# A change to a kernel

A Trainium2 kernel in Tile. Each change is traced through the code before it is run; then its result is given, and at the end why.

## The inputs

From the reference program:

~~~python
D_MODEL = 1024
BATCH = 1
SEQ = 1024
DEPTH = 1
N_META = 16
BLOCK = 128
MIX_WIDTH = D_MODEL
HG_HEADS = 4
HG_DK = 128
HG_DV = (MIX_WIDTH // 2) // HG_HEADS
SB_HEADS = 8
SB_DH = (MIX_WIDTH // 2) // SB_HEADS
HG_KEY = HG_HEADS * HG_DK
HG_VAL = HG_HEADS * HG_DV
SB_W = SB_HEADS * SB_DH
IN_COLS = 2 * HG_KEY + 2 * HG_VAL + 3 * SB_W
D_FF = ((8 * D_MODEL // 3 + 127) // 128) * 128
RMS_EPS = 1e-6
kernel_name = "hymba_hgrn2_stickbreaking_macaron"
_drawn_inputs = setup_inputs
def setup_inputs(seed: int = 0) -> dict:
    key = jax.random.key(seed)
    ks = jax.random.split(key, 16)
    f32 = jnp.float32
    nrm = lambda k, shape, s: jax.random.normal(k, shape, f32) * s
    gain = lambda k, shape: 1.0 + 0.02 * jax.random.normal(k, shape, f32)
    return {
        "x": jax.random.normal(ks[0], (BATCH, SEQ, D_MODEL), f32),
        "meta_tokens": nrm(ks[1], (N_META, D_MODEL), 1.0),
        "ffn1_norm": gain(ks[2], (DEPTH, D_MODEL)),
        "ffn1_w_in": nrm(ks[3], (DEPTH, D_MODEL, 2 * D_FF), D_MODEL ** -0.5),
        "ffn1_w_out": nrm(ks[4], (DEPTH, D_FF, D_MODEL), D_FF ** -0.5),
        "mix_norm": gain(ks[5], (DEPTH, D_MODEL)),
        "w_in": nrm(ks[6], (DEPTH, D_MODEL, IN_COLS), D_MODEL ** -0.5),
        "hgrn_lb_logits": nrm(ks[7], (DEPTH + 1, HG_KEY), 0.5),
        "hgrn_out_norm": gain(ks[8], (DEPTH, HG_VAL)),
        "sb_q_norm": gain(ks[9], (DEPTH, SB_DH)),
        "sb_k_norm": gain(ks[10], (DEPTH, SB_DH)),
        "w_out": nrm(ks[11], (DEPTH, MIX_WIDTH, D_MODEL), MIX_WIDTH ** -0.5),
        "ffn2_norm": gain(ks[12], (DEPTH, D_MODEL)),
        "ffn2_w_in": nrm(ks[13], (DEPTH, D_MODEL, 2 * D_FF), D_MODEL ** -0.5),
        "ffn2_w_out": nrm(ks[14], (DEPTH, D_FF, D_MODEL), D_FF ** -0.5),
    }
def setup_inputs(seed=0):
    import zlib
    import numpy as np
    out = dict(_drawn_inputs(seed))
    spreads = {}
    factors = {'meta_tokens': 3.144,
     'ffn1_norm': 5.987,
     'mix_norm': 3.866,
     'hgrn_lb_logits': 2.742,
     'hgrn_out_norm': 24.694,
     'sb_q_norm': 31.146,
     'sb_k_norm': 29.159,
     'ffn2_norm': 21.654}
    for name, (base, spread) in spreads.items():
        noise = np.random.default_rng([zlib.crc32(name.encode()), seed]).standard_normal(out[name].shape)
        drawn = base * np.exp(spread * noise) if base else spread * noise
        out[name] = __import__('jax').numpy.asarray(drawn.astype(out[name].dtype))
    for name, factor in factors.items():
        out[name] = (out[name] * factor).astype(out[name].dtype)
    return out
~~~

## The kernel

This version passes the check below. Lines that stand in the diff are not repeated here, as marked.

~~~python
# ... lines 1 to 4 stand in the diff
import concourse.tile as tile
from concourse import mybir
from concourse.bass_utils import run_bass_kernel_spmd
F32 = mybir.dt.float32
F32R = mybir.dt.float32r
BF16 = mybir.dt.bfloat16
U8 = mybir.dt.uint8
AF = mybir.ActivationFunctionType
ALU = mybir.AluOpType
PSUM = bass.MemoryType.PSUM
DRAM = bass.MemoryType.DRAM
P = 128
D = 1024
KT = D // P
SEQ = 1024
META = 16
T = META + SEQ
D_FF = 2816
EPS = 1e-6
THIRDS = [(0, 352), (352, 344), (696, 344)]
# ... lines 25 to 30 stand in the diff
        self.a, self.out = ins, out
    def pool(self, name, bufs=1, space=None, ctx=None):
        kw = {} if space is None else {"space": space}
        return (ctx or self.ctx).enter_context(
            self.tc.tile_pool(name=name, bufs=bufs, **kw)
        )
    def column(self, src, n, name):
        t = self.const.tile([P, n], F32, name=name)
        self.nc.sync.dma_start(t, src.rearrange("(k p) -> p k", p=P))
        return t
    def setup(self):
        nc, a = self.nc, self.a
        self.const = c = self.pool("const")
        self.dram = self.pool("scratch", space=DRAM)
        self.ident = c.tile([P, P], F32, name="ident")
        nc.vector.memset(self.ident, 1.0)
        nc.gpsimd.affine_select(
            out=self.ident, in_=self.ident, pattern=[[-1, P]],
            compare_op=ALU.is_equal, fill=0.0, base=0, channel_multiplier=1,
        )
        self.ones_d = c.tile([P, P], F32, name="ones_d")
        nc.vector.memset(self.ones_d, 1.0 / D)
        self.ones_v = c.tile([P, P], F32, name="ones_v")
        nc.vector.memset(self.ones_v, 1.0 / P)
        self.ones_h = c.tile([P, P], F32, name="ones_h")
        nc.vector.memset(self.ones_h, 0.0)
        for h in range(2):
            nc.vector.memset(self.ones_h[64 * h : 64 * h + 64, 64 * h : 64 * h + 64], 1.0 / 64)
        self.ident_b = c.tile([P, P], BF16, name="ident_b")
        nc.vector.tensor_copy(self.ident_b, self.ident)
        self.neg_b = c.tile([P, P], BF16, name="neg_b")
        nc.vector.memset(self.neg_b, 0.0)
        nc.gpsimd.affine_select(
            out=self.neg_b, in_=self.neg_b, pattern=[[-1, P]],
            compare_op=ALU.is_gt, fill=NEG, base=0, channel_multiplier=1,
        )
        self.eps = c.tile([P, 1], F32, name="eps")
        nc.vector.memset(self.eps, EPS)
        self.masks = c.tile([P, len(LEVELS), P], U8, name="masks")
        sd = c.tile([P, P], F32, name="sd")
        for i, n in enumerate(LEVELS):
            nc.vector.memset(sd, 1.0)
            nb = P // (2 * n)
            v = sd.rearrange("s (b r) -> s b r", r=2 * n)
            lo = sd.rearrange("s (b h r) -> s b h r", h=2, r=n)[:, :, 0, :]
            nc.vector.memset(lo, 0.0)
            nc.gpsimd.affine_select(
                out=v, in_=v, pattern=[[-2 * n, nb], [0, 2 * n]],
                compare_op=ALU.is_ge, fill=0.0, base=0, channel_multiplier=1,
            )
            nc.gpsimd.affine_select(
                out=v, in_=v, pattern=[[2 * n, nb], [0, 2 * n]],
                compare_op=ALU.is_gt, fill=0.0, base=n, channel_multiplier=-1,
            )
            nc.vector.tensor_copy(self.masks[:, i, :], sd)
        self.g1 = self.column(a["ffn1_norm"][0], KT, "g1")
        self.gm = self.column(a["mix_norm"][0], KT, "gm")
        self.g2 = self.column(a["ffn2_norm"][0], KT, "g2")
        self.og = self.column(a["hgrn_out_norm"][0], 4, "og")
        self.qg = c.tile([P, 1], F32, name="qg")
        self.kg = c.tile([P, 1], F32, name="kg")
        for h in range(2):
            s = slice(64 * h, 64 * h + 64)
            nc.sync.dma_start(self.qg[s], a["sb_q_norm"].rearrange("a d -> d a"))
            nc.sync.dma_start(self.kg[s], a["sb_k_norm"].rearrange("a d -> d a"))
        self.qg8 = c.tile([P, 1], F32, name="qg8")
        nc.vector.tensor_scalar_mul(self.qg8, self.qg, 1.0 / 8.0)
        l0 = self.column(a["hgrn_lb_logits"][0], 4, "l0")
        l1 = self.column(a["hgrn_lb_logits"][1], 4, "l1")
        mx = c.tile([P, 4], F32, name="mx")
        nc.vector.tensor_max(mx, l0, l1)
        nc.vector.tensor_sub(l0, l0, mx)
        nc.vector.tensor_sub(l1, l1, mx)
        nc.vector.tensor_sub(mx, l0, l1)
        self.lb = c.tile([P, 4], F32, name="lb")
        self.lbc = c.tile([P, 4], F32, name="lbc")
        nc.scalar.activation(self.lb, mx, AF.Sigmoid)
        nc.scalar.activation(self.lbc, mx, AF.Sigmoid, scale=-1.0)
    def weights(self, name, raw, split, ctx):
        self.wp = self.pool(name, ctx=ctx)
        self.raw_bufs, self.w_bufs = raw, split
    def split_w(self, view):
        nc = self.nc
        n = int(np.prod(view.shape[1:]))
        raw = self.wp.tile([P, n], F32, tag="raw", name="raw", bufs=self.raw_bufs)
        if len(view.shape) == 3:
            nc.sync.dma_start(raw.rearrange("p (k f) -> p k f", k=view.shape[1]), view)
        else:
            nc.sync.dma_start(raw, view)
        hi = self.wp.tile([P, n], F32R, tag="wh", name="wh", bufs=self.w_bufs)
        nc.scalar.copy(hi, raw)
        lo = self.wp.tile([P, n], F32R, tag="wl", name="wl", bufs=self.w_bufs)
        nc.vector.tensor_sub(lo, raw, hi.bitcast(F32))
# ... lines 124 to 140 stand in the diff
        acc = pool.tile([P, n], F32, tag="nacc", name="nacc", bufs=2)
        nc.scalar.activation(acc, hT[:, 0, c0 : c0 + n], AF.Square)
        for k in range(1, KT):
            sq = pool.tile([P, n], F32, tag="nsq", name="nsq", bufs=2)
            nc.scalar.activation(sq, hT[:, k, c0 : c0 + n], AF.Square)
            nc.vector.tensor_add(acc, acc, sq)
        ps = pps.tile([P, n], F32, tag=tag, name="nps")
        nc.tensor.matmul(ps, self.ones_d, acc, start=True, stop=True)
        r = pool.tile([P, n], F32, tag="nr", name="nr", bufs=2)
        nc.scalar.activation(r, ps, AF.Sqrt, bias=self.eps)
        nc.vector.reciprocal(r, r)
        for k in range(KT):
            t = pool.tile([P, n], F32, tag="nsq", name="nt", bufs=2)
            nc.vector.scalar_tensor_tensor(
                t, hT[:, k, c0 : c0 + n], gain[:, k : k + 1], r, ALU.mult, ALU.mult
            )
            nc.scalar.copy(xh[:, k, c0 : c0 + n], t)
            nc.gpsimd.tensor_sub(xl[:, k, c0 : c0 + n], t, xh[:, k, c0 : c0 + n].bitcast(F32))
    def ffn(self, hT, xh, xl, w_in, w_out, chunks, act, pin, pout, after_chunk, last_group=4):
        nc = self.nc
        nft = D_FF // P
        groups, f = [], 0
        while f < nft - last_group:
            n = min(2, nft - last_group - f)
            groups.append(list(range(f, f + n)))
            f += n
        groups.append(list(range(f, nft)))
        ring = {}
        def stage_in(ft):
            wg = self.col_tile(w_in, ft * P)
            wu = self.col_tile(w_in, D_FF + ft * P)
            for ci, (c0, n) in enumerate(chunks):
                g = pin.tile([P, n], F32, tag="in", name="g")
                self.product(g, wg, xh, xl, c0, n)
                u = pin.tile([P, n], F32, tag="in", name="u")
                self.product(u, wu, xh, xl, c0, n)
                sg = act.tile([P, n], F32, tag="sg", name="sg", bufs=2)
                nc.scalar.activation(sg, g, AF.Silu)
                nc.vector.tensor_mul(sg, sg, u)
                ah = act.tile([P, n], F32R, tag=f"ah{ci}", name="ah", bufs=self.act_bufs)
                nc.scalar.copy(ah, sg)
                al = act.tile([P, n], F32R, tag=f"al{ci}", name="al", bufs=self.act_bufs)
                nc.gpsimd.tensor_sub(al, sg, ah.bitcast(F32))
                ring[ft, ci] = ah, al
        def stage_out(group, last):
            ws = [self.split_w(w_out[ft * P : (ft + 1) * P, :]) for ft in group]
            for ci, (c0, n) in enumerate(chunks):
                for m in range(KT):
                    s = slice(m * P, (m + 1) * P)
                    o = pout.tile([P, n], F32, tag="out", name="o")
                    for i, ft in enumerate(group):
                        (wh, wl), (ah, al) = ws[i], ring[ft, ci]
                        end = i == len(group) - 1
                        nc.tensor.matmul(o, wh[:, s], ah, start=i == 0, stop=False)
                        nc.tensor.matmul(o, wl[:, s], ah, start=False, stop=False)
                        nc.tensor.matmul(o, wh[:, s], al, start=False, stop=end)
                    h = hT[:, m, c0 : c0 + n]
                    nc.vector.scalar_tensor_tensor(h, o, 0.5, h, ALU.mult, ALU.add)
                if last:
                    after_chunk(c0, n)
        pending = None
        for gi, group in enumerate(groups):
            for j, ft in enumerate(group):
                stage_in(ft)
                if j == 0 and pending is not None:
                    stage_out(pending, False)
                    pending = None
            pending = group
        stage_out(pending, True)
    def load_x(self, hT, pool, pps):
        nc, a = self.nc, self.a
        x, meta = a["x"][0], a["meta_tokens"]
        for c0, n in THIRDS:
            for r0 in range(c0, c0 + n, P):
                m = min(P, c0 + n - r0)
                row = pool.tile([P, D], F32, tag="row", name="row", bufs=2)
                if r0 == 0:
                    nc.sync.dma_start(row[:META], meta)
                    nc.scalar.dma_start(row[META:m], x[: m - META])
                else:
                    nc.sync.dma_start(row[:m], x[r0 - META : r0 - META + m])
                for q in range(2):
                    ps = pps.tile([P, 4, P], F32, tag="out", name="xps")
                    for k in range(4):
                        s = (4 * q + k) * P
                        nc.tensor.transpose(ps[:, k, :m], row[:m, s : s + P], self.ident[:m, :m])
                    dst = hT[:, 4 * q : 4 * q + 4, r0 : r0 + m]
                    if q == 0:
                        nc.scalar.copy(dst, ps[:, :, :m])
                    else:
                        nc.vector.tensor_copy(dst, ps[:, :, :m])
    def store_out(self, hT, pool, pps, c0, n):
        nc = self.nc
        for r0 in range(c0, c0 + n, P):
            for q in range(2):
                row = pool.tile([P, 512], F32, tag="nsq", name="orow", bufs=2)
                ps = pps.tile([P, 4, P], F32, tag="in", name="yps")
                for k in range(4):
                    nc.tensor.transpose(ps[:, k, :], hT[:, 4 * q + k, r0 : r0 + P], self.ident)
                dst = row.rearrange("p (k c) -> p k c", k=4)
                if q == 0:
                    nc.scalar.copy(dst, ps)
                else:
                    nc.vector.tensor_copy(dst, ps)
# ... lines 245 to 255 stand in the diff
        nc.vector.reciprocal(r, r)
        return r
    def project(self, xh, xl, col, chunks, use):
# ... lines 259 to 266 stand in the diff
        nc.tensor.transpose(ps[:META, :], vT[:, :META], self.ident)
        evac(ps, None)
        for q in range(2):
            ps = self.ptr.tile([P, 4, P], F32, tag="tr", name="vps4")
            for j in range(4):
# ... lines 272 to 282 stand in the diff
            nc.scalar.activation(KB[:, s], ps, AF.Sigmoid, scale=-1.0)
            nc.vector.tensor_scalar(
# ... lines 285 to 300 stand in the diff
            if q is None:
                nc.vector.tensor_copy(vm, ps[:META, :])
# ... lines 303 to 308 stand in the diff
                ps = self.pz.tile([P, 4, P], F32, tag="z", name="lvl")
                for j in range(4):
                    c = 4 * half + j
                    nc.tensor.matmul(
                        ps[:, j, :], KB[:, META + c * P : META + (c + 1) * P],
                        QA[:, c * P : (c + 1) * P], start=True, stop=True,
                    )
                if i is None:
                    m = self.ident.unsqueeze(1).broadcast_to([P, 4, P])
                    nc.vector.tensor_mul(attn[half], ps, m)
                else:
                    m = self.masks[:, i, :].unsqueeze(1).broadcast_to([P, 4, P])
# ... lines 321 to 326 stand in the diff
            if n <= 8:
                kb = KB.rearrange("p (b h r) -> p b h r", h=2, r=n)
                tk = tn[:, : T // n].rearrange("p (b h) -> p b h", h=2)
            else:
                kb = KB[:, META:].rearrange("p (b h r) -> p b h r", h=2, r=n)
                tk = tn[:, 1 : 1 + SEQ // n].rearrange("p (b h) -> p b h", h=2)
# ... lines 333 to 340 stand in the diff
            o = 0 if n <= 8 else 1
# ... lines 342 to 347 stand in the diff
        kms = pool.tile([META, P], F32, tag="kms", name="kms")
        nc.vector.tensor_copy(kms, km[:META, :])
        kn = pool.tile([P, 8, P], F32, tag="F", name="kn")
        for q in range(2):
            ps = self.ptr.tile([P, 4, P], F32, tag="tr", name="knp")
            for j in range(4):
# ... lines 354 to 359 stand in the diff
        nc.vector.tensor_copy(S[:, 0, :], ps)
        for q in range(2):
            ps = self.ptr.tile([P, 4, P], F32, tag="tr", name="up")
            js = [j for j in range(4) if 4 * q + j < 7]
            for j in js:
                c = 4 * q + j
                nc.tensor.matmul(ps[:, j, :], kn[:, c, :], vr[:, c, :], start=True, stop=True)
            for j in js:
                c = 4 * q + j
                nc.vector.scalar_tensor_tensor(
# ... lines 370 to 376 stand in the diff
                c = 4 * half + j
                nc.tensor.matmul(
                    ps[:, j, :], S[:, c, :], QA[:, c * P : (c + 1) * P], start=True, stop=False
                )
                nc.tensor.matmul(
# ... lines 382 to 400 stand in the diff
        lo = pool.tile([P, 512], F32R, tag="olo", name="olo", bufs=2)
        nc.scalar.copy(hi, t)
        nc.vector.tensor_sub(lo, t, hi.bitcast(F32))
        s = slice(512 * half, 512 * half + 512)
        nc.sync.dma_start(oD[k, :, 0, s], hi.bitcast(F32))
# ... lines 406 to 429 stand in the diff
            src = ps.unsqueeze(1) if q is None else ps
            hi = pool.tile([P, nj, P], F32R, tag="ohi", name="vhi", bufs=2)
            lo = pool.tile([P, nj, P], F32R, tag="olo", name="vlo", bufs=2)
            nc.scalar.copy(hi[:m], src[:m])
# ... lines 434 to 481 stand in the diff
            nc.gpsimd.memset(keep[:, nk : nk + 1], 1.0)
            q = qs[:, (bq + bi) * P : (bq + bi + 1) * P]
            for s0 in range(0, nk, size):
                n = min(size, nk - s0)
                z = self.pz.tile([P, n], F32, tag="z", name="z")
                last = s0 + n == nk
                nc.tensor.matmul(z, q, ks[0][:, s0 : s0 + n], start=True, stop=False)
                nc.tensor.matmul(z, q, ks[1][:, s0 : s0 + n], start=False, stop=not last)
                if last:
                    nc.tensor.matmul(
                        z[:, n - P :], self.ident_b, self.neg_b, start=False, stop=True
                    )
                nc.scalar.activation(keep[:, s0 : s0 + n], z, AF.Sigmoid, scale=-1.0)
                nc.scalar.activation(sig[:, s0 : s0 + n], z, AF.Sigmoid)
            kv = keep[:, 1 : nk + 1][:, ::-1]
            nc.vector.tensor_tensor_scan(
# ... lines 498 to 504 stand in the diff
                for j, (s0, m) in enumerate(grp):
                    nc.tensor.transpose(ps[:m, j, :], sig[:, s0 : s0 + m], self.ident)
                spans = [(0, 1, META), (1, len(grp), P)] if g0 == 0 else [(0, len(grp), P)]
                for j0, j1, m in spans:
                    d = wh[:m, g0 + j0 : g0 + j1, bi * P : (bi + 1) * P]
                    nc.scalar.copy(d, ps[:m, j0:j1, :])
                    nc.vector.tensor_sub(
                        wl[:m, g0 + j0 : g0 + j1, bi * P : (bi + 1) * P],
                        ps[:m, j0:j1, :], d.bitcast(F32),
                    )
        return wh, wl
    def sb_values(self, acc, v, wt, b0):
        nc = self.nc
        passes = [(0, 0), (1, 0), (0, 1)]
        for j in range(b0 + 3):
            m = META if j == 0 else P
            c = slice(128, 256) if j == b0 + 2 else slice(0, 256)
            for i, (a, b) in enumerate(passes):
                nc.tensor.matmul(
# ... lines 524 to 542 stand in the diff
                self.a["w_out"][0][k0 * P : (k0 + 4) * P, m * P : (m + 1) * P]
                .rearrange("(k p) f -> p k f", p=P)
            )
            ps = self.pproj.tile([P, n], F32, tag="proj", name="wo")
            self.product(ps, w, oT[0], oT[1], 0, n)
            h = hT[:, m, c0 : c0 + n]
            if k0 == 0:
                res = pool.tile([P, 512], F32, tag="res", name="res", bufs=2)
                nc.sync.dma_start(res, hD[m, :, c0 : c0 + n])
# ... lines 552 to 557 stand in the diff
        self.setup()
        hD = self.dram.tile([KT, P, T], F32, name="hD")
        qD = self.dram.tile([4, P, 2, SEQ], F32, name="qD")
        kD = self.dram.tile([4, P, 2, T], F32, name="kD")
        vD = self.dram.tile([4, P, 2, 9, P], F32, name="vD")
        oD = self.dram.tile([8, P, 2, SEQ], F32, name="oD")
        with ExitStack() as c0:
            with ExitStack() as c1:
                px = self.pool("xhat1", ctx=c1)
                xh = px.tile([P, KT, T], F32R, name="xh")
                xl = px.tile([P, KT, T], F32R, name="xl")
                with ExitStack() as c2:
                    self.weights("w1", 3, 5, c2)
                    ph = self.pool("h1", ctx=c2)
                    act = self.pool("act1", ctx=c2)
                    pin = self.pool("pin1", 4, PSUM, c2)
                    pout = self.pool("pout1", 4, PSUM, c2)
                    hT = ph.tile([P, KT, T], F32, name="hT")
                    with ExitStack() as c3:
                        rows = self.pool("rows", ctx=c3)
                        self.load_x(hT, rows, pout)
                    for t0, n in THIRDS:
                        self.norm_chunk(hT, self.g1, xh, xl, t0, n, act, pout, "out")
                    def done(t0, n):
                        for k in range(KT):
                            nc.scalar.dma_start(hD[k, :, t0 : t0 + n], hT[:, k, t0 : t0 + n])
                        self.norm_chunk(hT, self.gm, xh, xl, t0, n, act, pin, "in")
                    self.ffn(hT, xh, xl, a["ffn1_w_in"][0], a["ffn1_w_out"][0], THIRDS, act,
                             pin, pout, done)
                self.pproj = self.pool("pproj", 3, PSUM, c0)
# ... lines 588 to 622 stand in the diff
            xl = px.tile([P, KT, T], F32R, name="xl2")
            act = self.pool("act2", ctx=c1)
            pin = self.pool("pin2", 4, PSUM, c1)
            pout = self.pool("pout2", 4, PSUM, c1)
            for c0, n in HALVES:
                self.norm_chunk(hT, self.g2, xh, xl, c0, n, act, pout, "out")
            self.ffn(hT, xh, xl, a["ffn2_w_in"][0], a["ffn2_w_out"][0], HALVES, act, pin, pout,
                     lambda c0, n: self.store_out(hT, act, pin, c0, n))
NAMES = [
    "x", "meta_tokens", "ffn1_norm", "ffn1_w_in", "ffn1_w_out", "mix_norm", "w_in",
    "hgrn_lb_logits", "hgrn_out_norm", "sb_q_norm", "sb_k_norm", "w_out",
    "ffn2_norm", "ffn2_w_in", "ffn2_w_out",
]
def kernel(**inputs):
    nc = _bacc.Bacc("TRN2", target_bir_lowering=False, num_devices=1)
    arrays = {n: np.ascontiguousarray(inputs[n]) for n in NAMES}
    ins = {
        n: nc.dram_tensor(
            f"in_{n}_dram", v.shape, mybir.dt.from_np(v.dtype), kind="ExternalInput"
        ).ap()
        for n, v in arrays.items()
    }
    out = nc.dram_tensor("out_0_dram", (1, SEQ, D), F32, kind="ExternalOutput").ap()
    with tile.TileContext(nc) as tc, ExitStack() as ctx:
        Block(tc, ctx, ins, out).run()
    res = run_bass_kernel_spmd(nc, [{f"in_{n}_dram": v for n, v in arrays.items()}], core_ids=[0])
    return res.results[0]["out_0_dram"]
~~~

## The check

Each version is built for the chip and then run in the instruction-level simulator with its race detector on. The run must end, and the outputs must be finite and agree with the reference within bounds. A version can fail by a data race, a semaphore race, a deadlock, NaN or inf, wrong values, a read of memory that it has not written, or a refusal by the build. The simulator fills memory that was never written with NaN and refuses most reads of bytes that still belong to an earlier tile. Tile gives a tile its slot at its first write; tiles of one tag take their slots in the order in which the code first writes them, while other ready work may be reordered; a deadlock over slots is found when the kernel is built.

## Change 1, to the kernel above

~~~diff
--- before.py
+++ after.py
@@ -1,4 +1,5 @@
 from contextlib import ExitStack
+from itertools import chain
 import numpy as np
 import concourse.bacc as _bacc
 import concourse.bass as bass
@@ -25,6 +26,9 @@
 HALVES = [(META, 512), (META + 512, 512)]
 LEVELS = [1, 2, 4, 8, 16, 32, 64]
 NEG = -1e30
+def drain(gen):
+    for _ in gen:
+        pass
 class Block:
     def __init__(self, tc, ctx, ins, out):
         self.tc, self.nc, self.ctx = tc, tc.nc, ctx
@@ -124,17 +128,17 @@
         return hi, lo
     def col_tile(self, w, col):
         return self.split_w(w[:, col : col + P].rearrange("(k p) f -> p k f", p=P))
-    def product(self, ps, w, xh, xl, c0, n, stop=True, start=True):
+    def product(self, ps, w, xh, xl, c0, n, ks=None):
         nc = self.nc
         wh, wl = w
         nk = xh.shape[1]
-        for k in range(nk):
+        for k in ks or range(nk):
             s = slice(k * P, (k + 1) * P)
             xs = xh[:, k, c0 : c0 + n]
-            nc.tensor.matmul(ps, wh[:, s], xs, start=start and k == 0, stop=False)
+            nc.tensor.matmul(ps, wh[:, s], xs, start=k == 0, stop=False)
             nc.tensor.matmul(ps, wl[:, s], xs, start=False, stop=False)
             nc.tensor.matmul(
-                ps, wh[:, s], xl[:, k, c0 : c0 + n], start=False, stop=stop and k == nk - 1
+                ps, wh[:, s], xl[:, k, c0 : c0 + n], start=False, stop=k == nk - 1
             )
     def norm_chunk(self, hT, gain, xh, xl, c0, n, pool, pps, tag):
         nc = self.nc
@@ -245,11 +249,13 @@
                 nc.sync.dma_start(
                     self.out[0, r0 - META : r0 - META + P, 512 * q : 512 * q + 512], row
                 )
-    def rstd(self, pool, pps, tag, src, ones, n):
-        nc = self.nc
+    def square(self, pool, src, n):
         sq = pool.tile([P, n], F32, tag="rsq", name="rsq", bufs=2)
-        nc.scalar.activation(sq, src, AF.Square)
-        ps = pps.tile([P, n], F32, tag=tag, name="rps")
+        self.nc.scalar.activation(sq, src, AF.Square)
+        return sq
+    def rstd(self, pool, sq, ones, n):
+        nc = self.nc
+        ps = self.pz.tile([P, n], F32, tag="z", name="rps")
         nc.tensor.matmul(ps, ones, sq, start=True, stop=True)
         r = pool.tile([P, n], F32, tag="rr", name="rr", bufs=2)
         nc.scalar.activation(r, ps, AF.Sqrt, bias=self.eps)
@@ -259,8 +265,12 @@
         w = self.col_tile(self.a["w_in"][0], col)
         for ci, (c0, n) in enumerate(chunks):
             ps = self.pproj.tile([P, n], F32, tag="proj", name="proj")
-            self.product(ps, w, xh, xl, c0, n)
+            for part in range(2):
+                self.product(ps, w, xh, xl, c0, n, range(4 * part, 4 * part + 4))
+                if part == 0:
+                    yield
             use(ps, ci, c0, n)
+            yield
     def natural(self, vT, evac):
         nc = self.nc
         ps = self.ptr.tile([P, P], F32, tag="tr", name="vps")
@@ -272,11 +282,13 @@
                 s = META + (4 * q + j) * P
                 nc.tensor.transpose(ps[:, j, :], vT[:, s : s + P], self.ident)
             evac(ps, q)
-    def hgrn_head(self, h, xh, xl, pool, oD):
+    def hgrn_project(self, h, xh, xl, pool):
         nc = self.nc
         QA = pool.tile([P, SEQ], F32, tag="QA", name="QA")
         KB = pool.tile([P, T], F32, tag="KB", name="KB")
         F = pool.tile([P, T], F32, tag="F", name="F")
+        vT = pool.tile([P, T], F32, tag="vT", name="vT")
+        self.hg = QA, KB, F, vT
         def use_f(ps, ci, c0, n):
             s = slice(c0, c0 + n)
             nc.scalar.activation(F[:, s], ps, AF.Sigmoid)
@@ -285,16 +297,18 @@
                 F[:, s], F[:, s], self.lbc[:, h : h + 1], self.lb[:, h : h + 1], ALU.mult, ALU.add
             )
             nc.vector.tensor_scalar_mul(KB[:, s], KB[:, s], self.lbc[:, h : h + 1])
-        self.project(xh, xl, 512 + P * h, THIRDS, use_f)
         def use_q(ps, ci, c0, n):
             t = QA[:, c0 - META : c0 - META + n]
             nc.scalar.activation(t, ps, AF.Sigmoid)
             nc.vector.tensor_mul(t, t, ps)
-        self.project(xh, xl, P * h, HALVES, use_q)
-        vT = pool.tile([P, T], F32, tag="vT", name="vT")
         def use_v(ps, ci, c0, n):
             nc.scalar.copy(vT[:, c0 : c0 + n], ps)
-        self.project(xh, xl, 1024 + P * h, THIRDS, use_v)
+        yield from self.project(xh, xl, 1024 + P * h, THIRDS, use_v)
+        yield from self.project(xh, xl, 512 + P * h, THIRDS, use_f)
+        yield from self.project(xh, xl, P * h, HALVES, use_q)
+    def hgrn_attend(self, h, pool):
+        nc = self.nc
+        QA, KB, F, vT = self.hg
         vm = pool.tile([META, P], F32, tag="vm", name="vm")
         vr = pool.tile([P, 8, P], F32, tag="vr", name="vr")
         def evac_v(ps, q):
@@ -303,6 +317,7 @@
             else:
                 nc.scalar.copy(vr[:, 4 * q : 4 * q + 4, :], ps)
         self.natural(vT, evac_v)
+        yield
         attn = [pool.tile([P, 4, P], F32, tag=f"attn{i}", name="attn") for i in range(2)]
         def level(i):
             for half in range(2):
@@ -321,6 +336,7 @@
                     nc.vector.copy_predicated(attn[half], m, ps)
         level(None)
         nc.gpsimd.tensor_mul(QA, QA, F[:, META:])
+        yield
         tn = F
         for i, n in enumerate(LEVELS):
             level(i)
@@ -333,8 +349,10 @@
             nb = kb.shape[1]
             qa = QA.rearrange("p (b h r) -> p b h r", h=2, r=n)
             nq = qa.shape[1]
-            tq = tk[:, nb - nq :, 0:1].broadcast_to([P, nq, n])
-            nc.gpsimd.tensor_mul(qa[:, :, 1, :], qa[:, :, 1, :], tq)
+            nc.gpsimd.tensor_mul(
+                qa[:, :, 1, :], qa[:, :, 1, :],
+                tk[:, nb - nq :, 0:1].broadcast_to([P, nq, n]),
+            )
             nc.vector.tensor_mul(
                 kb[:, :, 0, :], kb[:, :, 0, :], tk[:, :, 1:2].broadcast_to([P, nb, n])
             )
@@ -342,6 +360,7 @@
             nt = pool.tile([P, nb + o], F32, tag=f"T{n}", name="Tn")
             nc.vector.tensor_mul(nt[:, o : o + nb], tk[:, :, 0], tk[:, :, 1])
             tn = nt
+            yield
         dec = tn
         km = self.ptr.tile([P, P], F32, tag="tr", name="km")
         nc.tensor.transpose(km[:META, :], KB[:, :META], self.ident)
@@ -354,6 +373,7 @@
                 s = META + (4 * q + j) * P
                 nc.tensor.transpose(ps[:, j, :], KB[:, s : s + P], self.ident)
             nc.scalar.copy(kn[:, 4 * q : 4 * q + 4, :], ps)
+        yield
         S = pool.tile([P, 8, P], F32, tag="vT", name="S")
         ps = self.ptr.tile([P, P], F32, tag="tr", name="s0")
         nc.tensor.matmul(ps, kms, vm, start=True, stop=True)
@@ -370,7 +390,8 @@
                     S[:, c + 1, :], S[:, c, :], dec[:, 1 + c : 2 + c], ps[:, j, :],
                     ALU.mult, ALU.add,
                 )
-        on = []
+        yield
+        self.on = []
         for half in range(2):
             ps = self.po.tile([P, 4, P], F32, tag="o", name="op")
             for j in range(4):
@@ -382,19 +403,25 @@
                     ps[:, j, :], vr[:, c, :], attn[half][:, j, :], start=False, stop=True
                 )
             ps = ps.rearrange("p j t -> p (j t)")
-            r = self.rstd(pool, self.pz, "z", ps, self.ones_v, 512)
+            sq = self.square(pool, ps, 512)
+            yield
+            r = self.rstd(pool, sq, self.ones_v, 512)
             o = pool.tile([P, 512], F32, tag=f"on{half}", name="on")
             nc.vector.scalar_tensor_tensor(
                 o, ps, self.og[:, h : h + 1], r, ALU.mult, ALU.mult
             )
-            on.append(o)
+            self.on.append(o)
+        yield
+    def hgrn_gate(self, h, xh, xl, pool, oD):
+        nc = self.nc
+        on = self.on
         def use_g(ps, ci, c0, n):
             t = pool.tile([P, 512], F32, tag="rsq", name="gt", bufs=2)
             nc.scalar.activation(t, ps, AF.Sigmoid)
             nc.vector.tensor_mul(t, t, ps)
             nc.gpsimd.tensor_mul(t, t, on[ci])
             self.put_o(oD, h, ci, t, pool)
-        self.project(xh, xl, 1536 + P * h, HALVES, use_g)
+        yield from self.project(xh, xl, 1536 + P * h, HALVES, use_g)
     def put_o(self, oD, k, half, t, pool):
         nc = self.nc
         hi = pool.tile([P, 512], F32R, tag="ohi", name="ohi", bufs=2)
@@ -406,24 +433,25 @@
         nc.sync.dma_start(oD[k, :, 1, s], lo.bitcast(F32))
     def sb_project(self, p, xh, xl, pool, qD, kD, vD):
         nc = self.nc
+        late = []
         def use(gain, dst, off):
             def f(ps, ci, c0, n):
-                r = self.rstd(pool, self.pz, "z", ps, self.ones_h, n)
-                nc.vector.scalar_tensor_tensor(r, ps, gain, r, ALU.mult, ALU.mult)
-                hi = pool.tile([P, n], F32R, tag="ohi", name="qhi", bufs=2)
-                lo = pool.tile([P, n], F32R, tag="olo", name="qlo", bufs=2)
-                nc.scalar.copy(hi, r)
-                nc.gpsimd.tensor_sub(lo, r, hi.bitcast(F32))
-                s = slice(c0 - off, c0 - off + n)
-                nc.sync.dma_start(dst[p, :, 0, s], hi.bitcast(F32))
-                nc.sync.dma_start(dst[p, :, 1, s], lo.bitcast(F32))
+                sq = self.square(pool, ps, n)
+                def rest():
+                    r = self.rstd(pool, sq, self.ones_h, n)
+                    nc.vector.scalar_tensor_tensor(r, ps, gain, r, ALU.mult, ALU.mult)
+                    hi = pool.tile([P, n], F32R, tag="ohi", name="qhi", bufs=2)
+                    lo = pool.tile([P, n], F32R, tag="olo", name="qlo", bufs=2)
+                    nc.scalar.copy(hi, r)
+                    nc.gpsimd.tensor_sub(lo, r, hi.bitcast(F32))
+                    s = slice(c0 - off, c0 - off + n)
+                    nc.sync.dma_start(dst[p, :, 0, s], hi.bitcast(F32))
+                    nc.sync.dma_start(dst[p, :, 1, s], lo.bitcast(F32))
+                late.append(rest)
             return f
-        self.project(xh, xl, 2048 + P * p, HALVES, use(self.qg8, qD, META))
-        self.project(xh, xl, 2560 + P * p, THIRDS, use(self.kg, kD, 0))
-        vT = pool.tile([P, T], F32, tag="vT", name="vT")
+        vT = pool.tile([P, T], F32, tag="vTs", name="vTs")
         def use_v(ps, ci, c0, n):
             nc.scalar.copy(vT[:, c0 : c0 + n], ps)
-        self.project(xh, xl, 3072 + P * p, THIRDS, use_v)
         def evac_v(ps, q):
             m = META if q is None else P
             j0, nj = (0, 1) if q is None else (1 + 4 * q, 4)
@@ -434,48 +462,76 @@
             nc.vector.tensor_sub(lo[:m], src[:m], hi[:m].bitcast(F32))
             nc.sync.dma_start(vD[p, :m, 0, j0 : j0 + nj, :], hi[:m].bitcast(F32))
             nc.sync.dma_start(vD[p, :m, 1, j0 : j0 + nj, :], lo[:m].bitcast(F32))
+        def gens():
+            yield from self.project(xh, xl, 2048 + P * p, HALVES, use(self.qg8, qD, META))
+            yield from self.project(xh, xl, 2560 + P * p, THIRDS, use(self.kg, kD, 0))
+            yield from self.project(xh, xl, 3072 + P * p, THIRDS, use_v)
+        for _ in gens():
+            todo, late[:] = late[:], []
+            yield
+            for f in todo:
+                f()
+        for f in late:
+            f()
         self.natural(vT, evac_v)
-    def sb_attend(self, p, half, pool, qD, kD, vD, oD):
-        nc = self.nc
-        blocks = range(4 * half, 4 * half + 4)
-        nk = META + P * (4 * half + 4)
-        t0 = 512 * half
-        nv = 1 + 4 * half + 4
-        v = []
-        for i, nm in enumerate("hl"):
-            vt = pool.tile([P, nv, P], F32R, tag="v" + nm, name="v" + nm, bufs=self.v_bufs)
-            nc.sync.dma_start(vt.bitcast(F32)[:, 1:nv, :], vD[p, :, i, 1:nv, :])
-            nc.sync.dma_start(vt.bitcast(F32)[:META, 0, :], vD[p, :META, i, 0, :])
-            v.append(vt)
-        ot = pool.tile([P, 512], F32, tag="ot", name="ot", bufs=2)
-        for hh in range(2):
+        yield
+    def sb_attend(self, half, pool, qD, kD, vD, oD, pairs, fetch):
+        nc = self.nc
+        first = 4 * half
+        nk = META + P * (first + 4)
+        nv = 1 + first + 4
+        def load_v(p):
+            v = []
+            for i, nm in enumerate("hl"):
+                vt = fetch.tile([P, nv, P], F32R, tag="v" + nm, name="v" + nm, bufs=self.v_bufs)
+                nc.sync.dma_start(vt.bitcast(F32)[:, 1:nv, :], vD[p, :, i, 1:nv, :])
+                nc.sync.dma_start(vt.bitcast(F32)[:META, 0, :], vD[p, :META, i, 0, :])
+                v.append(vt)
+            return v
+        def load_qk(p, hh):
             rows = slice(64 * hh, 64 * hh + 64)
-            qs = pool.tile([P, 512], F32R, tag="qs", name="qs", bufs=self.k_bufs)
+            qs = fetch.tile([P, 512], F32R, tag="qs", name="qs", bufs=self.k_bufs)
             ks = [
-                pool.tile([P, nk], F32R, tag=f"ks{i}", name="ks", bufs=self.k_bufs)
+                fetch.tile([P, nk], F32R, tag=f"ks{i}", name="ks", bufs=self.k_bufs)
                 for i in range(2)
             ]
             for i in range(2):
                 part = slice(64 * i, 64 * i + 64)
-                nc.sync.dma_start(qs.bitcast(F32)[part], qD[p, rows, i, t0 : t0 + 512])
+                nc.sync.dma_start(qs.bitcast(F32)[part], qD[p, rows, i, 512 * half : 512 * half + 512])
                 for j in range(2):
                     nc.sync.dma_start(ks[j].bitcast(F32)[part, :nk], kD[p, rows, j, :nk])
-            for b0 in (blocks[0], blocks[2]):
-                wt = self.sb_weights(pool, qs, ks, b0, b0 - blocks[0], nk)
+            return qs, ks
+        jobs = [(p, hh, bq) for p in pairs for hh in range(2) for bq in (0, 2)]
+        state = {}
+        for i in range(len(jobs) + 1):
+            if i < len(jobs):
+                p, hh, bq = jobs[i]
+                if hh == 0 and bq == 0:
+                    state["v", p] = load_v(p)
+                    state["o", p] = pool.tile([P, 512], F32, tag="ot", name="ot", bufs=2)
+                if bq == 0:
+                    state["qk", p, hh] = load_qk(p, hh)
+                qs, ks = state["qk", p, hh]
+                state["w", i] = self.sb_scores(pool, qs, ks, first + bq, bq, nk)
+                yield
+            if i > 0:
+                p, hh, bq = jobs[i - 1]
+                wt = self.sb_flip(pool, state.pop(("w", i - 1)), first + bq, nk)
+                yield
                 acc = self.po.tile([P, 256], F32, tag="o", name="oacc")
-                self.sb_values(acc, v, wt, b0)
-                nc.scalar.copy(ot[rows, (b0 - blocks[0]) * P :][:, :256], acc[rows, :])
-        self.put_o(oD, 4 + p, half, ot, pool)
-    def sb_weights(self, pool, qs, ks, b0, bq, nkm):
-        nc = self.nc
-        nj = 1 + nkm // P
-        wh = pool.tile([P, nj, 256], F32R, tag="wth", name="wth", bufs=self.wt_bufs)
-        wl = pool.tile([P, nj, 256], F32R, tag="wtl", name="wtl", bufs=self.wt_bufs)
+                self.sb_values(acc, state["v", p], wt, first + bq)
+                rows = slice(64 * hh, 64 * hh + 64)
+                nc.scalar.copy(state["o", p][rows, bq * P : bq * P + 256], acc[rows, :])
+                if hh == 1 and bq == 2:
+                    self.put_o(oD, 4 + p, half, state["o", p], pool)
+                yield
+    def sb_scores(self, pool, qs, ks, b0, bq, nkm):
+        nc = self.nc
+        out = []
         for bi in range(2):
-            b = b0 + bi
-            nk = META + P * (b + 1)
-            np_ = -(-nk // 512)
-            size = -(-nk // np_)
+            nk = META + P * (b0 + bi + 1)
+            pieces = -(-nk // 512)
+            size = -(-nk // pieces)
             size += size % 2
             keep = pool.tile([P, nkm + 1], F32, tag="keep", name="keep", bufs=self.s_bufs)
             sig = pool.tile([P, nkm], F32, tag="sig", name="sig", bufs=self.s_bufs)
@@ -498,7 +554,15 @@
                 out=kv, data0=kv, data1=kv, initial=1.0, op0=ALU.mult, op1=ALU.bypass
             )
             nc.gpsimd.tensor_mul(sig[:, :nk], sig[:, :nk], keep[:, 1 : nk + 1])
-            jobs = [(0, META)] + [(META + P * j, P) for j in range(b + 1)]
+            out.append(sig)
+        return out
+    def sb_flip(self, pool, sigs, b0, nkm):
+        nc = self.nc
+        nj = 1 + nkm // P
+        wh = pool.tile([P, nj, 256], F32R, tag="wth", name="wth", bufs=self.wt_bufs)
+        wl = pool.tile([P, nj, 256], F32R, tag="wtl", name="wtl", bufs=self.wt_bufs)
+        for bi, sig in enumerate(sigs):
+            jobs = [(0, META)] + [(META + P * j, P) for j in range(b0 + bi + 1)]
             for g0 in range(0, len(jobs), 4):
                 grp = jobs[g0 : g0 + 4]
                 ps = self.ptr.tile([P, 4, P], F32, tag="tr", name="tr")
@@ -524,19 +588,16 @@
                     acc[:, c], v[a][:m, j, :], wt[b][:m, j, c],
                     start=j == 0 and i == 0, stop=j == b0 + 2 and i == 2,
                 )
-    def load_o(self, oD, k0, half, pool):
+    def mix_out(self, k0, half, oD, hD, hT, pool):
+        nc = self.nc
         oT = []
         for i in range(2):
             t = pool.tile([P, 4, 512], F32R, tag=f"oT{i}", name="oT")
-            self.nc.sync.dma_start(
+            nc.sync.dma_start(
                 t.bitcast(F32),
                 oD[k0 : k0 + 4, :, i, 512 * half : 512 * half + 512].rearrange("k p t -> p k t"),
             )
             oT.append(t)
-        return oT
-    def mix_out(self, k0, half, oD, hD, hT, pool):
-        nc = self.nc
-        oT = self.load_o(oD, k0, half, pool)
         c0, n = HALVES[half]
         for m in range(KT):
             w = self.split_w(
@@ -552,6 +613,16 @@
                 nc.vector.tensor_add(h, ps, res)
             else:
                 nc.vector.tensor_add(h, ps, h)
+            yield
+    def weave(self, main, fill, ratio):
+        due = 0.0
+        for _ in main:
+            due += ratio
+            while due >= 1.0:
+                if next(fill, self) is self:
+                    due = -1e9
+                due -= 1.0
+        return fill
     def run(self):
         nc, tc, a = self.nc, self.tc, self.a
         self.act_bufs, self.wt_bufs = 4, 2
@@ -588,35 +659,38 @@
                 self.pz = self.pool("pz", 2, PSUM, c0)
                 self.ptr = self.pool("ptr", 2, PSUM, c0)
                 self.po = self.pool("po", 1, PSUM, c0)
-                self.weights("wm", 3, 3, c1)
+                self.weights("wm", 2, 3, c1)
                 mix = self.pool("mix", ctx=c1)
                 att = self.pool("att0", ctx=c1)
                 self.v_bufs, self.k_bufs, self.s_bufs, self.wt_bufs = 1, 2, 3, 1
-                for i in range(4):
-                    self.sb_project(i, xh, xl, mix, qD, kD, vD)
-                    self.hgrn_head(i, xh, xl, mix, oD)
-                    with tc.high_priority(offset=1500):
-                        self.sb_attend(i, 0, att, qD, kD, vD, oD)
+                with tc.manual_schedule(engines={nc.tensor.engine}):
+                    drain(self.hgrn_project(0, xh, xl, mix))
+                    for i in range(4):
+                        fill = self.sb_project(i, xh, xl, mix, qD, kD, vD)
+                        self.weave(self.hgrn_attend(i, mix), fill, 1.3)
+                        drain(fill)
+                        fill = self.hgrn_gate(i, xh, xl, mix, oD)
+                        if i < 3:
+                            fill = chain(fill, self.hgrn_project(i + 1, xh, xl, mix))
+                        self.weave(self.sb_attend(0, att, qD, kD, vD, oD, [i], att), fill, 1.5)
+                        drain(fill)
+            ph = self.pool("h2")
+            hT = ph.tile([P, KT, T], F32, name="hT2")
             with ExitStack() as c1:
+                fetch = self.pool("fetch", ctx=c1)
                 att = self.pool("att1", ctx=c1)
-                ph = self.pool("h2", ctx=c1)
-                hT = ph.tile([P, KT, T], F32, name="hT2")
                 self.weights("wo", 3, 4, c1)
                 mix = self.pool("mix2", ctx=c1)
                 self.v_bufs, self.k_bufs, self.s_bufs, self.wt_bufs = 1, 2, 3, 2
-                for p in range(4):
-                    with tc.high_priority(offset=6000):
-                        self.sb_attend(p, 1, att, qD, kD, vD, oD)
-                    if p < 3:
-                        self.mix_out(*[(0, 0), (0, 1), (4, 0)][p], oD, hD, hT, mix)
-                self.mix_out(4, 1, oD, hD, hT, mix)
-                for k in range(KT):
-                    nc.sync.dma_start(hD[k, :, META:], hT[:, k, META:])
+                with tc.manual_schedule(engines={nc.tensor.engine}):
+                    fill = chain(*[self.mix_out(k0, half, oD, hD, hT, mix)
+                                   for k0, half in ((0, 0), (0, 1), (4, 0))])
+                    self.weave(
+                        self.sb_attend(1, att, qD, kD, vD, oD, range(4), fetch), fill, 0.5
+                    )
+                    drain(fill)
+                    drain(self.mix_out(4, 1, oD, hD, hT, mix))
         with ExitStack() as c1:
-            ph = self.pool("h3", ctx=c1)
-            hT = ph.tile([P, KT, T], F32, name="hT3")
-            for k in range(KT):
-                nc.sync.dma_start(hT[:, k, META:], hD[k, :, META:])
             self.weights("w2", 3, 5, c1)
             px = self.pool("xhat2", ctx=c1)
             xh = px.tile([P, KT, T], F32R, name="xh2")
~~~

### Trace

1. The hunks, in order.
- `chain` is imported and `drain(gen)` added.
- `product` takes `ks` in place of `start`/`stop`.
- `rstd` is split into `square` (tag `rsq`, 2 buffers) and `rstd` (PSUM tag `z`).
- `project` becomes a generator with two yields per chunk.
- `hgrn_head` becomes `hgrn_project`, `hgrn_attend` and `hgrn_gate`, passing `self.hg` and `self.on`; v is projected first.
- `sb_project` defers its normalisation through `late` and uses new tag `vTs`.
- `sb_attend` walks `jobs`, and `sb_weights` becomes `sb_scores` plus `sb_flip`.
- `mix_out` yields per m; `weave` is new.
- `run` lowers raw buffers to 2, puts TensorE under `manual_schedule`, and keeps `hT2` in SBUF instead of passing it through `hD`.

2. `product`. Does the split accumulate correctly? With `ks=range(0,4)`, k=0 carries `start` and nothing carries `stop`. With `range(4,8)`, nothing starts, and k=7's third matmul has `stop`. Calls without `ks` take `range(nk)`, so `mix_out` with nk=4 stops at k=3. Other groups run between the halves, but in other live tiles. The Trainium skill's PSUM page says `first_mm` clears bits over one 2 KiB bank. Separate PSUM tiles hold separate banks, so the open `proj` group keeps its bits.

3. `square`/`rstd` under the weave. Can `rsq` with 2 slots run short? In `hgrn_attend`, `sq` is written, one yield passes, then `rstd` reads it. The fill gets one or two `next` calls there. If an sb square is pending, the first call runs `f()`, whose matmul frees it, then part 0; the second call may write one new square. That is two live at most. If none is pending, two calls hold at most one `use`. `rest` runs before the next product is emitted, so `proj` with 3 buffers is never short either.

4. `late`. Is a `rest` lost? After `use`, `project` yields; the loop does `todo, late[:] = late[:], []`. Python builds the right side first, so `todo` keeps the closure. It runs after the inner `yield`, and `natural(vT, ...)` comes only after the third projection. Nothing is dropped.

5. `hgrn_*` state. `self.hg` is set at the first `next` of `hgrn_project`; `drain` completes that before `hgrn_attend` unpacks it. For i+1, `hgrn_project` sits in the chain behind `hgrn_gate`, after the `hgrn_attend` weave. The old `S` (tag `vT`) and `kn` (tag `F`) have their last reads earlier in the code. `self.on` is complete when the gate starts, and `on0`/`on1` are rewritten only after the chain is drained. `po` with 1 slot: half 0 is released by the `o` product before half 1's first matmul. This closes.

6. Space in the first mixing phase, in bytes per partition with 32-byte padding. `const` 4384; `xh`+`xl` 66560; `wm` 2·4096+6·4096 = 32768; `mix` 54720 including `vTs` 4160; `att0` 52960. The sum is 211392, against about 208 KiB. Raw gave back 4096 while `vTs` took 4160, so the net change is +64 and it fits. In the second phase, `hT2` 33280, `fetch` 29952, `att1` about 74200, `wo` 22528, `mix2` 20480 and `const` are well below.

7. `weave`. Does exhausted `fill` loop? `next(fill, self) is self` sets `due=-1e9`, so the while ends. Remaining work is drained. `mix_out(4,1)` is built after all of `sb_attend(1)`, so its `oD` reads follow the writes in code.

8. `sb_attend` order. Per trip, `sb_scores(i)` is emitted, then a yield, then `sb_flip(i-1)`. Is `s_bufs`=3 enough for `sig`? Each `sb_scores` writes two `sig` tiles, which live until their transposes in `sb_flip`. Job 0 writes s0, s1. Job 1 writes s2 (third slot) and s3, which needs s0's slot. s0's last readers are `nc.tensor.transpose(ps[:m, j, :], sig[:, s0 : s0 + m], ...)` in `sb_flip(0)`, emitted after all score matmuls of job 1. Four tiles are asked of three slots; whether that cycles depends on how far TensorE can go without s3.

9. Half 0, `first`=0. Job 0 has nk 144 and 272, one piece each. Job 1 has b0=2: nk=400 (one piece) and nk=528, pieces = 2, size 264. s3 belongs to nk=528. Each piece writes a `z` tile; `keep` can read it, but `nc.scalar.activation(sig[:, s0 : s0 + n], z, AF.Sigmoid)` needs s3's slot, so both `z` stay live. `pz` has exactly 2 slots, both matmul groups fit, and TensorE moves on. The fill uses `proj` and no `z`. Then `sb_flip(0)` transposes s0 and the slot comes free. Job 2's second block has nk=272, one piece. Half 0 gets through with no slot to spare.

10. Half 1, `first`=4, again `s_bufs`=3 and the same `pz` of 2. Job 0 has nk 656 and 784, two pieces each, and s0, s1 take free slots. Job 1 is (p 0, hh 0, bq 2), b0=6: nk=912 has two pieces into s2. Then bi=1 has nk = 16+128·8 = 1040, and `pieces = -(-nk // 512)` = 3, size 347 rounded to 348: 348, 348, 344. s3 has no slot until `sb_flip(0)` reads s0. Piece 0 and piece 1 fill both `z` slots, each held by its blocked `sig` activation. Piece 2's matmul needs a third `z`.

11. Can anything break that? Under `manual_schedule(engines={nc.tensor.engine})` TensorE keeps the code's order, which the name and argument state; its body is not printed. Piece 2's matmul therefore stands before `sb_flip(0)`'s transposes. It waits for `z`, `z` waits for the `sig` activation, that waits for s3's slot, the slot waits for s0's transposes, and those wait behind piece 2. Reordering ScalarE or VectorE frees nothing, since no tile of `sig` other than s0 can go earlier: s1 and s2 are also read only by later flips. The old `sb_weights` transposed each `sig` before the next block's scores, so it never held four.

12. Remaining places. `v_bufs`=1: the loads for p+1 wait for `sb_values` of p, but no score matmul needs v, so there is no cycle. `k_bufs`=2: the flip reads no `qs`, so two sets suffice. `hT2` has no written columns below META, yet `HALVES` and `store_out` read only from META on.

13. Weighing. Values, operands and space close. The slot cycle at half 1, job 1, third piece holds on every schedule that keeps TensorE order, and it is met while the kernel is built. The forecast is a deadlock over `sig` and `z`. The doubt left is how strictly the unprinted `manual_schedule` holds that order.

Verdict before the run: it deadlocks (chance of passing: 6 in 100).

### Result

The version deadlocked.

~~~text
DeadlockException: Deadlock detected!
Tile sig_11517 (needed by I-11523, InstActivation from kernel.py::551) is waiting for a slot of tag 'sig' (without tag= or offset=, a tile's tag is its name) of pool 'att1' (bufs=3); all of that tag's slots are held by sig_11469, sig_11485, sig_11501.
Tile z_11529 (needed by I-11530, InstMatmult from kernel.py::544) is waiting for a slot of tag 'z' (without tag= or offset=, a tile's tag is its name) of pool 'pz' (bufs=2); all of that tag's slots are held by z_11519, z_11524.
Tile keep_11769 (needed by I-11771, InstMemset from kernel.py::538) is waiting for a slot of tag 'keep' (without tag= or offset=, a tile's tag is its name) of pool 'att1' (bufs=3); all of that tag's slots are held by keep_11516, keep_11648, keep_11664.
Tile res_11737 (needed by I-11738, InstDMACopy from kernel.py::612) is waiting for a slot of tag 'res' (without tag= or offset=, a tile's tag is its name) of pool 'mix2' (bufs=2); all of that tag's slots are held by res_11560, res_11636.
Tile vh_11904 (needed by I-11905, InstDMACopy from kernel.py::487) is waiting for a slot of tag 'vh' (without tag= or offset=, a tile's tag is its name) of pool 'fetch' (bufs=1); all of that tag's slots are held by vh_11452.
Tile vl_11907 (needed by I-11908, InstDMACopy from kernel.py::487) is waiting for a slot of tag 'vl' (without tag= or offset=, a tile's tag is its name) of pool 'fetch' (bufs=1); all of that tag's slots are held by vl_11455.
Tile qs_11911 (needed by I-11914, InstDMACopy from kernel.py::500) is waiting for a slot of tag 'qs' (without tag= or offset=, a tile's tag is its name) of pool 'fetch' (bufs=2); all of that tag's slots are held by qs_11459, qs_11639.
Tile ks_11912 (needed by I-11915, InstDMACopy from kernel.py::502) is waiting for a slot of tag 'ks0' of pool 'fetch' (bufs=2); all of that tag's slots are held by ks_11460, ks_11640.
[cut]
~~~

## Trying a fix

Steps 8, 10 and 11 found this fault. sig_11517 is the fourth `sig`, refused a slot by sig_11469, sig_11485 and sig_11501; z_11529 is the third piece's tile, kept out by z_11519 and z_11524. The second phase has to hold four `sig` tiles.

~~~diff
--- before.py
+++ after.py
@@ -682,5 +682,5 @@
                 self.weights("wo", 3, 4, c1)
                 mix = self.pool("mix2", ctx=c1)
-                self.v_bufs, self.k_bufs, self.s_bufs, self.wt_bufs = 1, 2, 3, 2
+                self.v_bufs, self.k_bufs, self.s_bufs, self.wt_bufs = 1, 2, 4, 2
                 with tc.manual_schedule(engines={nc.tensor.engine}):
                     fill = chain(*[self.mix_out(k0, half, oD, hD, hT, mix)
~~~

Two jobs hold at most four `sig` tiles, and `sb_flip` of the older job stands before the next scores, so every `z` drains. One more `keep` (4192 bytes) and `sig` (4160) bring the second phase to about 193200 of about 212,800 bytes. Half 0 stays at three slots: its longest block has two pieces, and four slots would not fit there. The remaining risk is a fault later in the second or last phase that this deadlock hid. Chance of passing: 89 in 100.

The patched version passed the check.

The pass confirms four `sig` slots in the second phase and three in the first, and shows no second fault; it was not run on a chip. The patch cures the fault for the check. It gives up 8352 bytes per partition and no overlap. "four slots would not fit there" holds only while `keep` takes `s_bufs` too: with two `keep` slots, four `sig` slots bring the first phase to 211360 bytes. No other place needs mending.

## Why change 1 failed

The slot rule comes from the build's message, the live count from the emission order: a tile beyond `bufs` waits for a freeing read, and it deadlocks where the engine held in code order cannot reach that read without it. Half 0 also asks four `sig` tiles of three slots and gets through, since two `z` slots hold all the pieces of the waiting block; the third piece in half 1 has no `z` slot. The split into `sb_scores` and `sb_flip` raised that count to four. Before it, each block's transposes came before the next block's scores in code. `keep` did not gain a second live job, as `nc.gpsimd.tensor_mul(sig[:, :nk], ...)` ends its use within its block.

On a chip. The build stops while the instructions are being ordered, so no program exists and nothing reaches a chip.

The trace in hindsight. The forecast was right. Step 10 decided it, with step 11 closing the cycle.

One false step. Step 11: "s1 and s2 are also read only by later flips"; `nc.gpsimd.tensor_mul(sig[:, :nk], ...)` reads them too, before any flip. The cycle is unaffected, as the flip is still the last reader.

The sums of step 6 recount to 211392 bytes against about 212,800. Step 11 rested on the unprinted body of `manual_schedule`; the stuck third piece fits the order it assumed. Step 9's claim for half 0 is borne out by the patched version, which passed with three slots there. The trace named no second fault, and the patched version showed none.

To carry over. When a change software-pipelines a producer ahead of its consumer on an engine kept in code order, count the tiles of each tag live across both jobs against `bufs`, at the largest trip. Where the count is over `bufs`, check whether the engine can still reach the freeing read: an instruction stalled for the missing slot may hold other slots, such as PSUM slots, that an earlier instruction on that engine needs.
